# A change to a kernel

A Trainium2 kernel in raw Bass for eight cores. Each change is traced through the code before it is run; then its result is given, and at the end why.

## The inputs

From the reference program:

~~~python
D_MODEL = 1024
BATCH = 4
SEQ = 4096
DEPTH = 1
N_HEADS_A = 8
HEAD_DIM_A = 64
V_DIM_A = 2 * HEAD_DIM_A
QK_WIDTH_A = N_HEADS_A * 2 * HEAD_DIM_A
WIDTH_A = N_HEADS_A * V_DIM_A
Q_BLOCK = 128
CHUNK = 128
N_GROUPS_B = 8
GROUP_DIM_B = 128
WIDTH_B = N_GROUPS_B * GROUP_DIM_B
SECTION_SIZES = (QK_WIDTH_A, QK_WIDTH_A, WIDTH_A, WIDTH_A, WIDTH_B, WIDTH_B, WIDTH_B, D_MODEL, D_MODEL)
IN_WIDTH = 3 * QK_WIDTH_A + WIDTH_A + 3 * WIDTH_B + 2 * D_MODEL
EPS = 1e-6
SUBLN_EPS = 1e-5
NEG_INF = -1e30
def setup_inputs(seed: int = 0) -> dict:
    key = jax.random.key(seed)
    ks = jax.random.split(key, 20)
    f32 = jnp.float32
    nrm = lambda k, shp, s: jax.random.normal(k, shp, f32) * s
    return {
        "x": jax.random.normal(ks[0], (BATCH, SEQ, D_MODEL), f32),
        "norm_g": 1.0 + nrm(ks[1], (DEPTH, D_MODEL), 0.02),
        "w_in": nrm(ks[2], (DEPTH, D_MODEL, IN_WIDTH), D_MODEL ** -0.5),
        "lam_q1": nrm(ks[3], (DEPTH, HEAD_DIM_A), 0.1),
        "lam_k1": nrm(ks[4], (DEPTH, HEAD_DIM_A), 0.1),
        "lam_q2": nrm(ks[5], (DEPTH, HEAD_DIM_A), 0.1),
        "lam_k2": nrm(ks[6], (DEPTH, HEAD_DIM_A), 0.1),
        "subln_g": 1.0 + nrm(ks[7], (DEPTH, V_DIM_A), 0.02),
        "ln_b_g": 1.0 + nrm(ks[8], (DEPTH, WIDTH_B), 0.02),
        "ln_b_b": nrm(ks[9], (DEPTH, WIDTH_B), 0.02),
        "w_s": nrm(ks[10], (DEPTH, N_GROUPS_B, CHUNK, CHUNK), CHUNK ** -0.5),
        "b_s": 1.0 + nrm(ks[11], (DEPTH, N_GROUPS_B, CHUNK), 0.02),
        "w_a": nrm(ks[12], (DEPTH, WIDTH_A, D_MODEL), WIDTH_A ** -0.5),
        "w_b": nrm(ks[13], (DEPTH, WIDTH_B, D_MODEL), WIDTH_B ** -0.5),
        "w_out": nrm(ks[14], (DEPTH, D_MODEL, D_MODEL), D_MODEL ** -0.5),
        "final_g": 1.0 + nrm(ks[15], (D_MODEL,), 0.02),
    }
~~~

## The kernel

This version passes the check below. Parts that the changes do not touch are left out, as marked.

~~~python
import contextlib
import numpy as np
import ml_dtypes
import concourse.bass as bass
import concourse.mybir as mybir
from concourse.bass_utils import run_bass_kernel_spmd
F32 = mybir.dt.float32
BF16 = mybir.dt.bfloat16
I32 = mybir.dt.int32
AF = mybir.ActivationFunctionType
ALU = mybir.AluOpType
NPBF = ml_dtypes.bfloat16
D = 1024
SEQ = 4096
NB = 32
NOWN = 16
NH = 8
EPS = 1e-6
SUBLN_EPS = 1e-5
LAM_INIT = 0.8 - 0.6 * 1.0
NEG = -30000.0
VW = 130
NX = 10
NP = 4
NWB = 4
WINDOW = [2, 3, 5, 9, 16, 16, 16, 16]
C_Q, C_K, C_V, C_ZA, C_U, C_VB, C_ZB, C_GA, C_GB = [i * 1024 for i in range(9)]
NPROJ = 20
HEADS = [7, 6, 5, 4, 3, 2, 1, 0]
GRAIN = [128, 128, 256, 512, 512, 512, 512, 512]
NDJ = 16
SPAN = {128: 127, 256: 383, 512: 895}
NQUANTA = 8 * NPROJ
def head_steps(h):
    W = WINDOW[h]
# ... lines 36 to 46 left out
def bias_column(h, kind, dj):
    return (h * 3 + kind) * NDJ + dj
NBIAS = 3 * NDJ * NH
def segments(h, step):
    G, j, which, c0, c1, i_d = step
# ... lines 52 to 85 left out
def tiles():
    return [(half, tg, c4) for half in range(2) for tg in range(4) for c4 in range(4)]
def first_units():
    return [0, 1, 2, 8, 9, 10, 3, 11] + [12, 13, 14, 15] + [u for i in range(4, 8) for u in (i, 12 + i)]
def first_schedule():
    units, done, out = first_units(), 0, []
    for t in range(NB):
        groups = max(0, (t - 2) // 4)
        ready = 0
        while ready < NPROJ and (units[ready] % 4 + 4 * (4 <= units[ready] < 8 or units[ready] >= 16)) < groups:
            ready += 1
        if t >= 8:
            done = min(done + 8, 8 * ready)
        out.append(done)
    return out
# ... lines 101 to 121 left out
def build_nc():
    nc = bass.Bass("TRN2", target_bir_lowering=False)
    def din(name, shape, dt=F32):
        return nc.dram_tensor(name, list(shape), dt, kind="ExternalInput").ap()
    x_d = din("x", [SEQ, D])
    w_in_d = din("w_in", [D, 9 * D])
# ... lines 128 to 142 left out
    out_d = nc.dram_tensor("out", [NOWN * 128, D], F32, kind="ExternalOutput").ap()
# ... lines 144 to 147 left out
    def sbuf(stack, name, shape, dt):
        return stack.enter_context(nc.sbuf_tensor("sb_" + name, list(shape), dt))
    def semaphore(name):
        return es.enter_context(nc.semaphore(name))
    with es:
        psall = es.enter_context(nc.psum_tensor("psall", [128, 4096], F32))
        def bank(i):
            return psall[:, i * 512:(i + 1) * 512]
        def tbank(i):
            return bank(i).bitcast(BF16)[:, 0:1024].rearrange("p (c t) -> p c t", c=8)
# ... lines 158 to 172 left out
        fst = sbuf(es, "fst", [128, 5 * NOWN], F32)
        epsc = sbuf(es, "epsc", [128, 1], F32)
        ones = sbuf(es, "ones", [128, 128], BF16)
        with es1:
            hT_oth = sbuf(es1, "hT_oth", [128, 8, NOWN * 128], BF16)
            V, KT, QT, wQ, wK, wV = [], [], [], [], [], []
            for b_ in range(2):
                V.append(sbuf(es1, "V%d" % b_, [128, NB, VW], BF16))
                KT.append(sbuf(es1, "KT%d" % b_, [128, SEQ], BF16))
                QT.append(sbuf(es1, "QT%d" % b_, [128, NOWN * 128], BF16))
                wQ.append(sbuf(es1, "wQ%d" % b_, [128, 8, 256], BF16))
                wK.append(sbuf(es1, "wK%d" % b_, [128, 8, 256], BF16))
                wV.append(sbuf(es1, "wV%d" % b_, [128, 8, 256], BF16))
                if b_ == 0:
                    with es1a:
                        xt = [sbuf(es1a, "xt%d" % i, [128, D], F32) for i in range(NX)]
                        xs = [sbuf(es1a, "xs%d" % i, [128, D], BF16) for i in range(2)]
                        st0 = sbuf(es1a, "st0", [128, 4 * NB], F32)
                        gbc = sbuf(es1a, "gbc", [128, D], F32)
            P = [sbuf(es1, "P%d" % i, [128, 2, 512], BF16) for i in range(NP)]
# ... lines 193 to 196 left out
            tri01 = sbuf(es1, "tri01", [128, 128], F32)
            trim = sbuf(es1, "trim", [128, 128], BF16)
            bias = sbuf(es1, "bias", [128, NBIAS], F32)
            lamv = sbuf(es1, "lamv", [128, 4 * 64], F32)
            junkp = sbuf(es1, "junkp", [128, 64], F32)
        with es2:
            WB = [sbuf(es2, "wh%d" % i, [128, 8, 512], BF16) for i in range(NWB)]
            Z = sbuf(es2, "Z", [128, NOWN, D], BF16)
            YA = sbuf(es2, "YA", [128, 8, NOWN * 128], BF16)
            YB = sbuf(es2, "YB", [128, 8, NOWN * 128], BF16)
            tA = [sbuf(es2, "tA%d" % i, [128, 512], BF16) for i in range(2)]
            tB = [sbuf(es2, "tB%d" % i, [128, 512], BF16) for i in range(2)]
        MT = Z[:].rearrange("p s d -> p (s d)").rearrange("p (c t) -> p c t", c=8)
        xr = [o_n[:].rearrange("p s d -> p (s d)").bitcast(F32)[:, i * D:(i + 1) * D] for i in range(8)]
        xr += [YA[:].rearrange("p c t -> p (c t)").bitcast(F32)[:, i * D:(i + 1) * D] for i in range(8)]
        fgb = c3[:].rearrange("p g t -> p (g t)")
        s_const = semaphore("s_const")
        s_mask_c = semaphore("s_mask_c")
        s_bias = semaphore("s_bias")
        s_lamv = semaphore("s_lamv")
        s_sgc = semaphore("s_sgc")
        s_gbc = semaphore("s_gbc")
        s_x = [semaphore("s_x%d" % i) for i in range(NX)]
        s_wqkv = [[semaphore("s_w%s%d" % (c, i)) for c in "kqv"] for i in range(2)]
        s_wh = [semaphore("s_wh%d" % i) for i in range(NWB)]
        s_c2 = semaphore("s_c2")
        s_fg = semaphore("s_fg")
        s_xr = [semaphore("s_xr%d" % i) for i in range(NOWN)]
        s_out = semaphore("s_out")
        s_sq = semaphore("s_sq")
        s_ms = semaphore("s_ms")
        s_rt = semaphore("s_rt")
        s_rc = semaphore("s_rc")
        s_xs = semaphore("s_xs")
        s_tp = semaphore("s_tp")
        s_hta = semaphore("s_hta")
        s_htd = semaphore("s_htd")
        s_lamp = semaphore("s_lamp")
        s_lame = semaphore("s_lame")
        s_ssz = semaphore("s_ssz")
        s_vones = semaphore("s_vones")
        s_proj = semaphore("s_proj")
        s_pev = semaphore("s_pev")
        s_pea = semaphore("s_pea")
        s_qk = semaphore("s_qk")
        s_exp = semaphore("s_exp")
        s_pv = semaphore("s_pv")
        s_mask = semaphore("s_mask")
        s_oc = [semaphore("s_oc%d" % i) for i in range(3)]
        s_ch = semaphore("s_ch")
        s_rs = semaphore("s_rs")
        s_full = [semaphore("s_full%d" % i) for i in range(8)]
        s_empty = [semaphore("s_empty%d" % i) for i in range(8)]
        s_wsb = semaphore("s_wsb")
        s_vbs = semaphore("s_vbs")
        s_on = semaphore("s_on")
        s_vn = semaphore("s_vn")
        s_unit = semaphore("s_unit")
        s_fsq = semaphore("s_fsq")
        s_fms = semaphore("s_fms")
        s_frt = semaphore("s_frt")
        s_fo2 = semaphore("s_fo2")
        STEPS = [(p, st) for p in range(NH) for st in head_steps(HEADS[p])]
        DONE = [d for p in range(NH) for d in quanta_of(p)]
        FIRST = [sum(1 for p, _ in STEPS if p < q) for q in range(NH + 1)]
        NSTEPS = len(STEPS)
        MASKED = [sum(1 for _, s in STEPS[:n] if s[5] >= 0 and not s[2]) for n in range(NSTEPS + 1)]
        PVS = [sum(1 for _, s in STEPS[:n] if s[5] < 0 or s[2] or s[4] - s[3] > 128) for n in range(NSTEPS + 1)]
        def group_of(n):
            return 4 * STEPS[n][0] + STEPS[n][1][0]
        LAST_IN = {}
        for n, (p, (G, j, which, c0, c1, i_d)) in enumerate(STEPS):
            for i in range(c0 // 128, c1 // 128):
                for m in range(2):
                    ob = (2 * i + m) // 3
                    LAST_IN[4 * p + G, ob] = n
        USE = psum_uses()
        WSRC = [(w_in_d, C_VB), (w_in_d, C_VB + 512), (w_in_d, C_ZA), (w_in_d, C_ZA + 512),
                (w_in_d, C_U), (w_in_d, C_U + 512), (w_in_d, C_ZB), (w_in_d, C_ZB + 512),
                (w_a_d, 0), (w_in_d, C_GA), (w_a_d, 512), (w_in_d, C_GA + 512),
                (w_b_d, 0), (w_in_d, C_GB), (w_b_d, 512), (w_in_d, C_GB + 512),
                (w_out_d, 0), (w_out_d, 512)]
        LAST_OF = [("vb", hf, NOWN - 1) for hf in range(2)]
        LAST_OF += [(job, half, 3, 3) for job in ("za", "u", "zb") for half in range(2)]
        LAST_OF += [("g", br, half, 3, 3) for br in range(2) for half in range(2)]
        JOB_OF = [0, 1, 2, 3, 4, 5, 6, 7, 8, 8, 9, 9, 10, 10, 11, 11, 12, 12]
        def hT_blk(bi):
            return (hT_own, bi) if bi < NOWN else (hT_oth, bi - NOWN)
        def oreg(i, m):
            r = 2 * i + m
            return psall[:, (4 + r // 3) * 512 + (r % 3) * VW:(4 + r // 3) * 512 + (r % 3 + 1) * VW], r // 3
        FIRST_UNITS = first_units()
        def evicted(p, u):
            return NPROJ // 2 + NPROJ * (p - 1) + u + 1
        def full(eng, key):
            b, used = USE[key]
            eng.wait_ge(s_full[b], used + 1)
        def emptied(eng, key):
            b, used = USE[key]
            eng.wait_ge(s_empty[b], used + 1)
        def gate_read(eng, a):
            if a < 32:
                eng.wait_ge(s_unit, a + 1)
            else:
                br, n = divmod(a - 32, 32)
                emptied(eng, ("y", br) + tiles()[n])
        def ht_done(eng, t):
            if t % 2 == 0:
                eng.wait_ge(s_hta, t // 2 + 1)
            else:
                eng.wait_ge(s_htd, t // 2 + 1)
        def sp_program():
            e = nc.sync
            for t in range(NB):
                if t == 1:
                    e.dma_start(out=gbc[:], in_=ng_d[:].partition_broadcast(128)).then_inc(s_gbc, 16)
                    e.dma_start(out=ident[:], in_=ident_d[:, :]).then_inc(s_const, 16)
                if t == NX:
                    e.dma_start(out=sgc[:], in_=sgc_d[:, :]).then_inc(s_sgc, 16)
                    e.dma_start(out=lamv[:], in_=lam_d[:].partition_broadcast(128)).then_inc(s_lamv, 16)
                    e.dma_start(out=trim[:], in_=tri_d[:, :]).then_inc(s_mask_c, 16)
                    e.dma_start(out=bias[:], in_=bias_d[:, :]).then_inc(s_bias, 16)
                if t >= NX:
                    e.wait_ge(s_xs, t - NX + 1)
                e.dma_start(out=xt[t % NX][:], in_=x_d[t * 128:(t + 1) * 128, :]).then_inc(s_x[t % NX], 16)
            e.dma_start(out=wst[:], in_=wst_d.rearrange("g s t -> s g t")).then_inc(s_c2, 16)
            e.dma_start(out=tri01[:], in_=tri01_d[:, :]).then_inc(s_c2, 16)
# ... lines 324 to 326 left out
            full(e, ("ya", NOWN - 1))
            for s in range(8):
                e.dma_start(out=xr[s], in_=x_d[s * 128:(s + 1) * 128, :]).then_inc(s_xr[s], 16)
            e.wait_ge(s_unit, 32)
            e.dma_start(out=fgb, in_=fg_d[:].partition_broadcast(128)).then_inc(s_fg, 16)
            full(e, ("y", 0, 1, 3, 3))
            for s in range(8, NOWN):
                e.dma_start(out=xr[s], in_=x_d[s * 128:(s + 1) * 128, :]).then_inc(s_xr[s], 16)
            for s in range(NOWN):
                for hf in range(2):
                    e.wait_ge(s_fo2, 2 * s + hf + 1)
                    e.dma_start(out=out_d[s * 128:(s + 1) * 128, hf * 512:(hf + 1) * 512],
                                in_=xr[s][:, hf * 512:(hf + 1) * 512]).then_inc(s_out, 16)
            e.wait_ge(s_out, 16 * 2 * NOWN)
        def pool_program():
            e = nc.gpsimd
            def v_ones(b_):
                e.memset(V[b_][:, :, 128:129], 1.0).then_inc(s_vones, 1)
                e.memset(V[b_][:, :, 129:130], 0.0).then_inc(s_vones, 1)
            def pair_weights(pp):
                hp = HEADS[2 * pp] // 2
                for wt, c0, s_w in ((wK, C_K, 0), (wQ, C_Q, 1), (wV, C_V, 2)):
                    e.dma_start(out=wt[pp % 2][:], in_=w_in_d[:, c0 + hp * 256:c0 + (hp + 1) * 256].rearrange(
                        "(dc p) c -> p dc c", p=128)).then_inc(s_wqkv[pp % 2][s_w], 16)
            def gate_weights(n, ch):
                src, c0 = WSRC[n]
                e.dma_start(out=WB[n % NWB][:, :, ch * 256:(ch + 1) * 256],
                            in_=src[:, c0 + ch * 256:c0 + (ch + 1) * 256].rearrange(
                                "(dc p) c -> p dc c", p=128)).then_inc(s_wh[n % NWB], 16)
            v_ones(0)
            e.wait_ge(s_x[0], 16)
            pair_weights(0)
            e.wait_ge(s_hta, NOWN)
            e.wait_ge(s_htd, NOWN)
            v_ones(1)
            pair_weights(1)
            e.wait_ge(s_mask_c, 16)
            step_weights = 0
            for n, (p, (G, j, which, c0, c1, i_d)) in enumerate(STEPS):
                if n == FIRST[p] and p in (2, 4):
                    e.wait_ge(s_proj, NPROJ * p)
                    pair_weights(p // 2 + 1)
                if p == NH - 1 and step_weights < 8:
                    if step_weights == 0:
                        e.wait_ge(s_proj, NPROJ * NH)
                    gate_weights(step_weights // 2, step_weights % 2)
                    step_weights += 1
                if i_d >= 0 and not which:
                    e.wait_ge(s_exp, n + 1)
                    blk = P[n % NP][:, :, c0:c0 + 128]
                    e.tensor_tensor(out=blk, in0=blk, in1=trim[:, :].unsqueeze(1).to_broadcast([128, 2, 128]),
                                    op=ALU.mult).then_inc(s_mask, 1)
            for n in range(NWB, len(WSRC)):
                full(e, LAST_OF[JOB_OF[n - NWB]])
                for ch in range(2):
                    gate_weights(n, ch)
        def pe_program():
            e = nc.tensor
            def transposes(t):
                e.wait_ge(s_xs, t + 1)
                if t >= 4:
                    ht_done(e, t - 4)
                for dc in range(8):
                    mm = e.transpose(tbank(t % 4)[:, dc, :], xs[t % 2][:, dc * 128:(dc + 1) * 128], ident[:])
                mm.then_inc(s_tp, 1)
            def quantum(p, k):
                u, q = divmod(k, 8)
                b = 7
                if p == 0:
                    i = u
                    u = FIRST_UNITS[i]
                    b = 4 + i % 4
                    if q == 0 and i >= 4:
                        e.wait_ge(s_pea if i % 2 else s_pev, (i - 4) // 2 + 1)
                    if q == 0:
                        for t in range(4 * (u % 4), 4 * (u % 4) + 4):
                            ht_done(e, t + NOWN * (4 <= u < 8 or u >= 16))
                elif q == 0:
                    e.wait_ge(s_pev, evicted(p, u) - 1)
                w0 = HEADS[p] % 2 * 128
                wi = p // 2 % 2
                if q == 0 and p % 2 == 0 and u in (0, 8, 12):
                    e.wait_ge(s_wqkv[wi][{0: 0, 8: 1, 12: 2}[u]], 16 * (p // 4 + 1))
                if u < 12:
                    wt = wK[wi] if u < 8 else wQ[wi]
                    tg = u if u < 8 else u - 8
                    ht = hT_own if tg < 4 else hT_oth
                    lo = (tg % 4) * 512
                    mm = e.matmul(bank(b), lhsT=wt[:, q, w0:w0 + 128], rhs=ht[:, q, lo:lo + 512],
                                  start=(q == 0), stop=(q == 7))
                else:
                    b4 = q // 2
                    ht, lb = hT_blk((u - 12) * 4 + b4)
                    for dc in range(4 * (q % 2), 4 * (q % 2) + 4):
                        mm = e.matmul(bank(b)[:, b4 * 128:(b4 + 1) * 128], lhsT=ht[:, dc, lb * 128:(lb + 1) * 128],
                                      rhs=wV[wi][:, dc, w0:w0 + 128], start=(dc == 0), stop=(dc == 7))
                if q == 7:
                    mm.then_inc(s_proj, 1)
            def qk(n):
                p, (G, j, which, c0, c1, i_d) = STEPS[n]
                bi = NOWN * which + j
                if n == 0:
                    e.wait_ge(s_pev, NPROJ // 2)
                    e.wait_ge(s_pea, NPROJ // 2)
                elif n == FIRST[p]:
                    e.wait_ge(s_pev, evicted(p, 11))
                if n >= 2:
                    e.wait_ge(s_exp, n - 1)
                for m in range(2):
                    S = bank(2 * (n % 2) + m)
                    mm = e.matmul(S[:, c0:c1], lhsT=KT[p % 2][64 * m:64 * m + 64, bi * 128:(bi + 1) * 128],
                                  rhs=QT[p % 2][64 * m:64 * m + 64, G * 512 + c0:G * 512 + c1], start=True, stop=True)
                mm.then_inc(s_qk, 1)
            begun = set()
            def pv_block(n, i):
                p, (G, j, which, c0, c1, i_d) = STEPS[n]
                g = 4 * p + G
                for m in range(2):
                    reg, ob = oreg(i, m)
                    first = (g, ob) not in begun
                    begun.add((g, ob))
                    if g and first:
                        e.wait_ge(s_oc[ob], g)
                    mm = e.matmul(reg, lhsT=P[n % NP][:, m, i * 128:(i + 1) * 128], rhs=V[p % 2][:, NOWN * which + j, :],
                                  start=first, stop=False, skip_group_check=True)
                return mm
            def pv(n):
                p, (G, j, which, c0, c1, i_d) = STEPS[n]
                if n == 0:
                    e.wait_ge(s_vones, 2)
                elif n == FIRST[p]:
                    e.wait_ge(s_vones, 4)
                    e.wait_ge(s_pev, evicted(p, 19))
                if which and i_d >= 0:
                    e.wait_ge(s_mask, MASKED[n])
                    mm = pv_block(n - 1, i_d)
                if PVS[n + 1] > PVS[n]:
                    e.wait_ge(s_exp, n + 1)
                for i in range(c0 // 128, c1 // 128):
                    if which or i != i_d:
                        mm = pv_block(n, i)
                if PVS[n + 1] > PVS[n]:
                    mm.then_inc(s_pv, 1)
            e.wait_ge(s_const, 16)
            sched = first_schedule()
            for t in range(NB):
                transposes(t)
                for k in range(sched[t - 1] if t else 0, sched[t]):
                    quantum(0, k)
            for k in range(sched[-1], NQUANTA):
                quantum(0, k)
            qk(0)
            for n in range(NSTEPS):
                p = STEPS[n][0]
                if n + 1 < NSTEPS:
                    qk(n + 1)
                quanta = range(DONE[n - 1] if n > FIRST[p] else 0, DONE[n])
                late = len(quanta) and quanta[0] % 8 == 0
                if late:
                    pv(n)
# ... lines 487 to 490 left out
            def ready(key):
                b, used = USE[key]
                if used:
                    e.wait_ge(s_empty[b], used)
                elif 4 <= b < 7:
                    e.wait_ge(s_oc[b - 4], 4 * NH)
                return b
            def channel_major(key, wt, srcT, c4, tg):
                b = ready(key)
                for dc in range(8):
                    mm = e.matmul(bank(b), lhsT=wt[:, dc, c4 * 128:(c4 + 1) * 128],
                                  rhs=srcT[:, dc, tg * 512:(tg + 1) * 512], start=(dc == 0), stop=(dc == 7))
                mm.then_inc(s_full[b], 1)
            e.wait_ge(s_exp, NSTEPS)
            e.wait_ge(s_pev, evicted(NH - 1, NPROJ - 1))
            e.wait_ge(s_wsb, 1)
            for hf in range(2):
                b = ready(("rw", hf))
                e.matmul(bank(b), lhsT=ones[:], rhs=wsb[:, 4 * hf:4 * hf + 4, :], start=True, stop=True
                         ).then_inc(s_full[b], 1)
            for hf in range(2):
                e.wait_ge(s_wh[hf], 32)
                for s in range(NOWN):
                    b = ready(("vb", hf, s))
                    for dc in range(8):
                        mm = e.matmul(bank(b), lhsT=hT_own[:, dc, s * 128:(s + 1) * 128], rhs=WB[hf][:, dc, :],
                                      start=(dc == 0), stop=(dc == 7))
                    mm.then_inc(s_full[b], 1)
            for half, tg, c4 in tiles():
                if tg == 0 and c4 == 0:
                    e.wait_ge(s_wh[2 + half], 32)
                channel_major(("za", half, tg, c4), WB[2 + half], hT_own, c4, tg)
            for n, (half, tg, c4) in enumerate(tiles()):
                if tg == 0 and c4 == 0:
                    e.wait_ge(s_wh[half], 64)
                channel_major(("u", half, tg, c4), WB[half], hT_own, c4, tg)
# ... lines 527 to 533 left out
            for half, tg, c4 in tiles():
                if tg == 0 and c4 == 0:
                    e.wait_ge(s_wh[2 + half], 64)
                channel_major(("zb", half, tg, c4), WB[2 + half], hT_own, c4, tg)
# ... lines 538 to 540 left out
                for i in range(4):
                    mm = e.matmul(bank(b)[:, i * 128:(i + 1) * 128], lhsT=Z[:, 4 * tg + i, g * 128:(g + 1) * 128],
                                  rhs=wsb[:, g, :], start=True, stop=True)
                mm.then_inc(s_full[b], 1)
            for br in range(2):
                srcT = YB if br else YA
                for half, tg, c4 in tiles():
                    wy = 2 * half
                    if tg == 0 and c4 == 0:
                        e.wait_ge(s_wh[wy], 32 * (3 + br))
                        e.wait_ge(s_wh[wy + 1], 32 * (3 + br))
                    if half == 0 and c4 == 0:
                        if br:
                            e.wait_ge(s_unit, 16 + 4 * tg + 4)
                        else:
                            for s in range(4 * tg, 4 * tg + 4):
                                emptied(e, ("ya", s))
                    channel_major(("y", br, half, tg, c4), WB[wy], srcT, c4, tg)
                    channel_major(("g", br, half, tg, c4), WB[wy + 1], hT_own, c4, tg)
            e.wait_ge(s_wh[0], 160)
            e.wait_ge(s_wh[1], 160)
            for s in range(NOWN):
                e.wait_ge(s_unit, 32 + 16 + 4 * (s // 4) + 4)
                for hf in range(2):
                    b = ready(("out", hf, s))
                    for ec in range(8):
                        mm = e.matmul(bank(b), lhsT=MT[:, ec, s * 128:(s + 1) * 128], rhs=WB[hf][:, ec, :],
                                      start=(ec == 0), stop=(ec == 7))
                    mm.then_inc(s_full[b], 1)
        def act_program():
            e = nc.scalar
            def square(t):
                c4 = 4 * t
                e.wait_ge(s_x[t % NX], 16 * (t // NX + 1))
                if t:
                    e.wait_ge(s_sq, t)
                e.activation(out=junk[:], in_=xt[t % NX][:], func=AF.Square,
                             accum_out=st0[:, c4:c4 + 1]).then_inc(s_sq, 1)
            def root(t):
                c4 = 4 * t
                e.wait_ge(s_ms, t + 1)
                e.activation(out=st0[:, c4 + 2:c4 + 3], in_=st0[:, c4 + 1:c4 + 2], func=AF.Sqrt).then_inc(s_rt, 1)
            def evict(t):
                e.wait_ge(s_tp, t + 1)
                ht, lb = hT_blk(t)
                e.activation(out=ht[:, :, lb * 128:(lb + 1) * 128], in_=tbank(t % 4),
                             func=AF.Copy).then_inc(s_hta, 1)
            def proj_evict(i):
                u = FIRST_UNITS[i]
                e.wait_ge(s_proj, i + 1)
                if u < 12:
                    dst = KT if u < 8 else QT
                    lo = u * 512 if u < 8 else (u - 8) * 512
                    ins = e.activation(out=dst[0][:, lo:lo + 512], in_=bank(4 + i % 4), func=AF.Copy)
                else:
                    vg = u - 12
                    ins = e.activation(out=V[0][:, vg * 4:(vg + 1) * 4, 0:128],
                                       in_=bank(4 + i % 4).rearrange("p (b e) -> p b e", b=4), func=AF.Copy)
                ins.then_inc(s_pea, 1)
            sched = first_schedule()
            done = 0
            for i in range(NB + 4):
                if i < NB:
                    square(i)
                if 0 <= i - 1 < NB:
                    root(i - 1)
                if 0 <= i - 3 < NB and (i - 3) % 2 == 0:
                    evict(i - 3)
                units = sched[i - 4] // 8 if i >= 4 else 0
                for k in range(done, units):
                    if k % 2:
# ... lines 612 to 617 left out
            e.wait_ge(s_lamp, 2)
            e.activation(out=lamw[:, 2:4], in_=lamw[:, 0:2], func=AF.Exp).then_inc(s_lame, 1)
            e.wait_ge(s_bias, 16)
            for n, (p, step) in enumerate(STEPS):
# ... lines 622 to 624 left out
                S = psall[:, (n % 2) * 1024:(n % 2 + 1) * 1024].rearrange("p (m n) -> p m n", m=2)
                for a, b, col in segments(HEADS[p], step):
                    ex = e.activation(out=P[n % NP][:, :, a:b], in_=S[:, :, a:b], func=AF.Exp, scale=0.125,
                                      bias=bias[:, col:col + 1])
                ex.then_inc(s_exp, 1)
            for hf in range(2):
                for s in range(NOWN):
                    b, used = USE[("vb", hf, s)]
                    c1 = 2 * s + hf
                    e.wait_ge(s_full[b], used + 1)
                    e.activation(out=Z[:, s, hf * 512:(hf + 1) * 512], in_=bank(b), func=AF.Gelu_apprx_tanh,
                                 accum_out=lst[:, c1:c1 + 1]).then_inc(s_empty[b], 1)
            e.wait_ge(s_rs, 1)
            for job, dst, func in (("za", YA, AF.Silu), ("u", YB, AF.Gelu_apprx_tanh)):
                for half, tg, c4 in tiles():
                    b, used = USE[(job, half, tg, c4)]
                    e.wait_ge(s_full[b], used + 1)
                    e.activation(out=dst[:, half * 4 + c4, tg * 512:(tg + 1) * 512], in_=bank(b),
                                 func=func).then_inc(s_empty[b], 1)
            a = 0
            for key, func in [(("zb",) + x, AF.Silu) for x in tiles()] + [
                    (("g", br) + x, AF.Sigmoid) for br in range(2) for x in tiles()]:
                b, used = USE[key]
                e.wait_ge(s_full[b], used + 1)
                if a >= 2:
                    gate_read(e, a - 2)
                e.activation(out=tA[a % 2][:], in_=bank(b), func=func).then_inc(s_empty[b], 1)
                a += 1
            def final_root(s):
                e.wait_ge(s_fms, s + 1)
                e.activation(out=fst[:, 5 * s + 3:5 * s + 4], in_=fst[:, 5 * s + 2:5 * s + 3], func=AF.Sqrt,
                             scale=1.0 / D, bias=epsc[:, 0:1]).then_inc(s_frt, 1)
            for s in range(NOWN):
                for hf in range(2):
                    emptied(e, ("out", hf, s))
                    if s or hf:
                        e.wait_ge(s_fsq, 2 * s + hf)
                    e.activation(out=junk[:, 0:512], in_=xr[s][:, hf * 512:(hf + 1) * 512], func=AF.Square,
                                 accum_out=fst[:, 5 * s + hf:5 * s + hf + 1]).then_inc(s_fsq, 1)
                if s:
                    final_root(s - 1)
            final_root(NOWN - 1)
        def dve_program():
            e = nc.vector
            steps = [0]
            def then_next(ins):
                steps[0] += 1
                ins.then_inc(s_ch, 1)
                e.wait_ge(s_ch, steps[0])
            def rsqrt_magic(xin, yout, tmp):
                then_next(e.tensor_scalar(out=yout.bitcast(I32), in0=xin.bitcast(I32), scalar1=1, scalar2=None,
                                          op0=ALU.arith_shift_right))
                then_next(e.tensor_scalar(out=yout.bitcast(I32), in0=yout.bitcast(I32), scalar1=-1,
                                          scalar2=0x5f3759df, op0=ALU.mult, op1=ALU.add))
                for _ in range(3):
                    then_next(e.tensor_tensor(out=tmp, in0=yout, in1=yout, op=ALU.mult))
                    then_next(e.tensor_tensor(out=tmp, in0=tmp, in1=xin, op=ALU.mult))
                    then_next(e.tensor_scalar(out=tmp, in0=tmp, scalar1=-0.5, scalar2=1.5, op0=ALU.mult, op1=ALU.add))
                    then_next(e.tensor_tensor(out=yout, in0=yout, in1=tmp, op=ALU.mult))
            then_next(e.memset(ss_all[:], 0.0))
            then_next(e.memset(lst[:], 0.0))
            then_next(e.memset(fst[:], 0.0))
            then_next(e.memset(epsc[:], EPS))
            then_next(e.memset(ones[:], 1.0))
            e.wait_ge(s_gbc, 16)
            def mean_square(t):
                c4 = 4 * t
                e.wait_ge(s_sq, t + 1)
                e.tensor_scalar(out=st0[:, c4 + 1:c4 + 2], in0=st0[:, c4:c4 + 1], scalar1=1.0 / D, scalar2=EPS,
                                op0=ALU.mult, op1=ALU.add).then_inc(s_ms, 1)
            def normalize(t):
                c4 = 4 * t
                e.wait_ge(s_rt, t + 1)
                e.reciprocal(out=st0[:, c4 + 3:c4 + 4], in_=st0[:, c4 + 2:c4 + 3]).then_inc(s_rc, 1)
                e.wait_ge(s_rc, t + 1)
                if t >= 2:
                    e.wait_ge(s_tp, t - 1)
                e.scalar_tensor_tensor(out=xs[t % 2][:], in0=xt[t % NX][:], scalar=st0[:, c4 + 3:c4 + 4], in1=gbc[:],
                                       op0=ALU.mult, op1=ALU.mult).then_inc(s_xs, 1)
            def evict(t):
                e.wait_ge(s_tp, t + 1)
                ht, lb = hT_blk(t)
                e.tensor_copy(out=ht[:, :, lb * 128:(lb + 1) * 128], in_=tbank(t % 4)).then_inc(s_htd, 1)
            def proj_evict(p, u):
                b = 7
                e.wait_ge(s_proj, NPROJ * p + u + 1)
                if p == 0:
                    b = 4 + u % 4
                    u = FIRST_UNITS[u]
                if u < 12:
                    dst = KT if u < 8 else QT
                    lo = u * 512 if u < 8 else (u - 8) * 512
                    e.tensor_copy(out=dst[p % 2][:, lo:lo + 512], in_=bank(b)).then_inc(s_pev, 1)
                else:
                    vg = u - 12
                    e.tensor_copy(out=V[p % 2][:, vg * 4:(vg + 1) * 4, 0:128],
                                  in_=bank(b).rearrange("p (b e) -> p b e", b=4)).then_inc(s_pev, 1)
            def out_copy(g, ob, n):
                e.wait_ge(s_pv, PVS[n + 1])
                k = 2 if ob == 2 else 3
                e.tensor_copy(out=fo[g % 2][:, 3 * ob:3 * ob + k, :].rearrange("p r e -> p (r e)"),
                              in_=psall[:, (4 + ob) * 512:(4 + ob) * 512 + k * VW]).then_inc(s_oc[ob], 1)
            NPIECES = 7
            def finalize(g, k):
                h, G = HEADS[g // 4], g % 4
                maps = fo[g % 2][:].rearrange("p (i m) e -> p i m e", m=2)
                if k == 0:
                    for ob in range(3):
                        e.wait_ge(s_oc[ob], g + 1)
                    then_next(e.reciprocal(out=rl[:, 0:8], in_=fo[g % 2][:, :, 128]))
                rr = rl[:, 0:8].rearrange("p (i m) -> p i m", m=2)
                o_g = o_n[:, 4 * G:4 * G + 4, h * 128:(h + 1) * 128]
                if k == 1:
                    then_next(e.tensor_scalar(out=rl[:, 8:12], in0=rr[:, :, 1], scalar1=neglam[:, 0:1], scalar2=None,
                                              op0=ALU.mult))
                if k == 2:
                    e.tensor_tensor(out=fin[0][:], in0=maps[:, :, 0, 0:128],
                                    in1=rr[:, :, 0:1].to_broadcast([128, 4, 128]), op=ALU.mult)
                if k == 3:
                    then_next(e.tensor_tensor(out=fin[1][:], in0=maps[:, :, 1, 0:128],
                                              in1=rl[:, 8:12].unsqueeze(2).to_broadcast([128, 4, 128]), op=ALU.mult))
                if k == 4:
                    then_next(e.tensor_tensor(out=o_g, in0=fin[0][:], in1=fin[1][:], op=ALU.add))
                if k == 5:
                    then_next(e.tensor_tensor(out=fin[0][:], in0=o_g, in1=o_g, op=ALU.mult))
                if k == 6:
                    ss = ss_all[:].rearrange("p (s h) -> p s h", h=NH)
                    then_next(e.reduce_sum(out=ss[:, 4 * G:4 * G + 4, h:h + 1], in_=fin[0][:], axis=mybir.AxisListType.X))
            sched = first_schedule()
            done = 0
            for i in range(NB + 4):
                if 0 <= i - 1 < NB:
                    mean_square(i - 1)
                if 0 <= i - 2 < NB:
                    normalize(i - 2)
                if 0 <= i - 3 < NB and (i - 3) % 2 == 1:
                    evict(i - 3)
                if i == 24:
                    e.wait_ge(s_lamv, 16)
                    e.scalar_tensor_tensor(out=junkp[:, 0:64], in0=lamv[:, 0:64], scalar=1.0, in1=lamv[:, 64:128], op0=ALU.mult,
                                           op1=ALU.mult, accum_out=lamw[:, 0:1]).then_inc(s_lamp, 1)
                    e.wait_ge(s_lamp, 1)
                    e.scalar_tensor_tensor(out=junkp[:, 0:64], in0=lamv[:, 128:192], scalar=1.0, in1=lamv[:, 192:256],
                                           op0=ALU.mult, op1=ALU.mult, accum_out=lamw[:, 1:2]).then_inc(s_lamp, 1)
                units = sched[i - 4] // 8 if i >= 4 else 0
                for k in range(done, units):
                    if k % 2 == 0:
                        proj_evict(0, k)
                done = units
            for k in range(done, NPROJ):
                if k % 2 == 0:
                    proj_evict(0, k)
            e.wait_ge(s_hta, NOWN)
            e.wait_ge(s_lame, 1)
            then_next(e.tensor_tensor(out=lamw[:, 4:5], in0=lamw[:, 3:4], in1=lamw[:, 2:3], op=ALU.subtract))
            then_next(e.tensor_scalar(out=neglam[:], in0=lamw[:, 4:5], scalar1=-LAM_INIT, scalar2=None, op0=ALU.add))
            e.wait_ge(s_sgc, 16)
            then_next(e.tensor_scalar(out=sgc[:], in0=sgc[:], scalar1=1.0 - LAM_INIT, scalar2=None, op0=ALU.mult))
# ... lines 783 to 786 left out
            for n in range(NSTEPS):
                p = STEPS[n][0]
                g = group_of(n)
                for u in range(DONE[n - 1] // 8 if n > FIRST[p] else 0, DONE[n] // 8):
                    if p + 1 < NH:
                        proj_evict(p + 1, u)
# ... lines 793 to 806 left out
            then_next(e.tensor_scalar(out=ss_all[:], in0=ss_all[:], scalar1=1.0 / 128, scalar2=SUBLN_EPS, op0=ALU.mult,
                                      op1=ALU.add))
            rsqrt_magic(ss_all[:], rs_all[:], rs_tmp[:])
            e.memset(tB[0][:], 0.0).then_inc(s_rs, 1)
# ... lines 811 to 813 left out
            for hf in range(2):
                b, used = USE[("rw", hf)]
                e.wait_ge(s_full[b], used + 1)
                for g in range(4 * hf, 4 * hf + 4):
                    ins = e.scalar_tensor_tensor(out=c3[:, g, :], in0=bank(b)[:, g % 4 * 128:(g % 4 + 1) * 128],
                                                 scalar=lnb[:, g:g + 1], in1=c3[:, g, :], op0=ALU.mult, op1=ALU.add)
                ins.then_inc(s_empty[b], 1)
            for hf in range(2):
                for s in range(NOWN):
# ... lines 823 to 827 left out
                    if hf == 0:
                        o_s = o_n[:, s, :].rearrange("p (h e) -> p h e", h=NH)
                        rsb = rs_all[:, s * NH:(s + 1) * NH].unsqueeze(2).to_broadcast([128, NH, 128])
                        e.tensor_tensor(out=o_s, in0=o_s, in1=rsb, op=ALU.mult).then_inc(s_on, 1)
            then_next(e.tensor_tensor(out=mean, in0=s1v[:, :, 0], in1=s1v[:, :, 1], op=ALU.add))
            then_next(e.tensor_scalar(out=mean, in0=mean, scalar1=1.0 / D, scalar2=None, op0=ALU.mult))
            then_next(e.tensor_tensor(out=var, in0=s2v[:, :, 0], in1=s2v[:, :, 1], op=ALU.add))
            then_next(e.tensor_scalar(out=var, in0=var, scalar1=1.0 / D, scalar2=EPS, op0=ALU.mult, op1=ALU.add))
            then_next(e.tensor_tensor(out=tmp, in0=mean, in1=mean, op=ALU.mult))
            then_next(e.tensor_tensor(out=var, in0=var, in1=tmp, op=ALU.subtract))
# ... lines 838 to 840 left out
            for s in range(NOWN):
                e.tensor_scalar(out=Z[:, s, :], in0=Z[:, s, :], scalar1=lst[:, 96 + s:97 + s],
                                scalar2=lst[:, 112 + s:113 + s], op0=ALU.mult, op1=ALU.add).then_inc(s_vn, 1)
            for s in range(NOWN):
                if s % 4 == 0:
# ... lines 846 to 851 left out
            for a, (half, tg, c4) in enumerate(tiles()):
# ... lines 853 to 856 left out
                e.scalar_tensor_tensor(out=tB[0][:].rearrange("p (i t) -> p i t", i=4),
                                       in0=bank(b).rearrange("p (i t) -> p i t", i=4), scalar=lng[:, g:g + 1],
                                       in1=c3g, op0=ALU.mult, op1=ALU.add).then_inc(s_empty[b], 1)
                emptied(e, ("mix", half, tg, c4))
                y_t = YB[:, g, tg * 512:(tg + 1) * 512]
# ... lines 862 to 868 left out
            for br in range(2):
                for half, tg, c4 in tiles():
# ... lines 871 to 876 left out
                    else:
# ... lines 878 to 883 left out
                        emptied(e, ("y", 0, half, tg, c4))
                        e.tensor_tensor(out=m_t, in0=tB[n % 2][:], in1=m_t, op=ALU.add).then_inc(s_unit, 1)
                    a += 1
            def final_scale(s):
                e.wait_ge(s_frt, s + 1)
                then_next(e.reciprocal(out=fst[:, 5 * s + 4:5 * s + 5], in_=fst[:, 5 * s + 3:5 * s + 4]))
                for hf in range(2):
                    xh = xr[s][:, hf * 512:(hf + 1) * 512]
                    e.scalar_tensor_tensor(out=xh, in0=xh, scalar=fst[:, 5 * s + 4:5 * s + 5],
                                           in1=fgb[:, hf * 512:(hf + 1) * 512], op0=ALU.mult,
                                           op1=ALU.mult).then_inc(s_fo2, 1)
            e.wait_ge(s_fg, 16)
            for s in range(NOWN + 2):
                if 0 < s <= NOWN:
                    e.wait_ge(s_fsq, 2 * s)
                    e.tensor_tensor(out=fst[:, 5 * s - 3:5 * s - 2], in0=fst[:, 5 * s - 5:5 * s - 4],
                                    in1=fst[:, 5 * s - 4:5 * s - 3], op=ALU.add).then_inc(s_fms, 1)
                if s < NOWN:
                    e.wait_ge(s_xr[s], 16)
                    for hf in range(2):
                        b, used = USE[("out", hf, s)]
                        e.wait_ge(s_full[b], used + 1)
                        xh = xr[s][:, hf * 512:(hf + 1) * 512]
                        e.tensor_tensor(out=xh, in0=xh, in1=bank(b), op=ALU.add).then_inc(s_empty[b], 1)
                if s == NOWN:
                    final_scale(s - 2)
# ... lines 910 to 918 left out
def _core_order(p):
    own = [2 * s + p for s in range(NOWN)]
    oth = [2 * s + 1 - p for s in range(NOWN)]
    return own, oth
# ... lines 923 to 948 left out
        bias = np.zeros((128, NBIAS), f32)
# ... lines 950 to 962 left out
def assemble(results):
    out = np.zeros((4, SEQ, D), np.float32)
    for c in range(8):
        b, p = c // 2, c % 2
        own, _ = _core_order(p)
        r = np.asarray(results[c]["out"]).reshape(NOWN, 128, D)
        ov = out[b].reshape(NB, 128, D)
        for s, blk in enumerate(own):
            ov[blk] = r[s]
    return out
def kernel(**inputs):
    nc = build_nc()
    in_maps = make_in_maps(**inputs)
    res = run_bass_kernel_spmd(nc, in_maps, core_ids=list(range(8)))
    return assemble(res.results)
~~~

## The check

Each version is built for the chip and then run in the instruction-level simulator with its race detector on. The run must end, and the outputs must be finite and agree with the reference within bounds. A version can fail by a data race, a semaphore race, a deadlock, NaN or inf, wrong values, a read of memory that it has not written, or a refusal by the build. The simulator fills memory that was never written with NaN and refuses most reads of bytes that still belong to an earlier tile. The race detector takes semaphore waits and drains, with what follows from them, as order. Queue order serves between TensorE's matmuls and transposes, except in the row-tile case below; on another engine it does not order a compute instruction's write after an earlier compute instruction's read, whatever the distance. It also counts as data races, when nothing orders them, two engines on one PSUM bank and 32-partition quadrant, reads included; two matmuls from different row tiles of one tiling mode into one bank and quadrant; and two Pool instructions in which different Q7 cores both read or both write the same 16 partitions, the cores being counted from each operand's start partition. A wait on an engine's compute instruction covers its earlier compute instructions. Most reads of SBUF or PSUM bytes last written under another tensor's name are refused, padding included.

## Change 1, to the kernel above

~~~diff
--- before.py
+++ after.py
@@ -218,13 +218,14 @@
         s_gbc = semaphore("s_gbc")
         s_x = [semaphore("s_x%d" % i) for i in range(NX)]
         s_wqkv = [[semaphore("s_w%s%d" % (c, i)) for c in "kqv"] for i in range(2)]
+        s_second = [semaphore("s_second%s" % c) for c in "kqv"]
         s_wh = [semaphore("s_wh%d" % i) for i in range(NWB)]
         s_c2 = semaphore("s_c2")
         s_fg = semaphore("s_fg")
         s_xr = [semaphore("s_xr%d" % i) for i in range(NOWN)]
         s_out = semaphore("s_out")
         s_sq = semaphore("s_sq")
-        s_ms = semaphore("s_ms")
+        s_eps = semaphore("s_eps")
         s_rt = semaphore("s_rt")
         s_rc = semaphore("s_rc")
         s_xs = semaphore("s_xs")
@@ -348,6 +349,12 @@
                 for wt, c0, s_w in ((wK, C_K, 0), (wQ, C_Q, 1), (wV, C_V, 2)):
                     e.dma_start(out=wt[pp % 2][:], in_=w_in_d[:, c0 + hp * 256:c0 + (hp + 1) * 256].rearrange(
                         "(dc p) c -> p dc c", p=128)).then_inc(s_wqkv[pp % 2][s_w], 16)
+            def first_weights(i, second):
+                h = HEADS[1 if second else 0]
+                w0 = h % 2 * 128
+                wt, c0 = ((wK, C_K), (wQ, C_Q), (wV, C_V))[i]
+                e.dma_start(out=wt[0][:, :, w0:w0 + 128], in_=w_in_d[:, c0 + h * 128:c0 + (h + 1) * 128].rearrange(
+                    "(dc p) c -> p dc c", p=128)).then_inc(s_second[i] if second else s_wqkv[0][i], 16)
             def gate_weights(n, ch):
                 src, c0 = WSRC[n]
                 e.dma_start(out=WB[n % NWB][:, :, ch * 256:(ch + 1) * 256],
@@ -355,7 +362,14 @@
                                 "(dc p) c -> p dc c", p=128)).then_inc(s_wh[n % NWB], 16)
             v_ones(0)
             e.wait_ge(s_x[0], 16)
-            pair_weights(0)
+            first_weights(0, False)
+            e.wait_ge(s_x[3], 16)
+            first_weights(1, False)
+            e.wait_ge(s_x[6], 16)
+            first_weights(2, False)
+            for i in range(3):
+                e.wait_ge(s_xs, 12 + 5 * i)
+                first_weights(i, True)
             e.wait_ge(s_hta, NOWN)
             e.wait_ge(s_htd, NOWN)
             v_ones(1)
@@ -407,6 +421,8 @@
                 wi = p // 2 % 2
                 if q == 0 and p % 2 == 0 and u in (0, 8, 12):
                     e.wait_ge(s_wqkv[wi][{0: 0, 8: 1, 12: 2}[u]], 16 * (p // 4 + 1))
+                if q == 0 and p == 1 and u in (0, 8, 12):
+                    e.wait_ge(s_second[{0: 0, 8: 1, 12: 2}[u]], 16)
                 if u < 12:
                     wt = wK[wi] if u < 8 else wQ[wi]
                     tg = u if u < 8 else u - 8
@@ -578,8 +594,11 @@
                              accum_out=st0[:, c4:c4 + 1]).then_inc(s_sq, 1)
             def root(t):
                 c4 = 4 * t
-                e.wait_ge(s_ms, t + 1)
-                e.activation(out=st0[:, c4 + 2:c4 + 3], in_=st0[:, c4 + 1:c4 + 2], func=AF.Sqrt).then_inc(s_rt, 1)
+                if t == 0:
+                    e.wait_ge(s_eps, 1)
+                e.wait_ge(s_sq, t + 1)
+                e.activation(out=st0[:, c4 + 2:c4 + 3], in_=st0[:, c4:c4 + 1], func=AF.Sqrt, scale=1.0 / D,
+                             bias=epsc[:, 0:1]).then_inc(s_rt, 1)
             def evict(t):
                 e.wait_ge(s_tp, t + 1)
                 ht, lb = hT_blk(t)
@@ -684,14 +703,9 @@
             then_next(e.memset(ss_all[:], 0.0))
             then_next(e.memset(lst[:], 0.0))
             then_next(e.memset(fst[:], 0.0))
-            then_next(e.memset(epsc[:], EPS))
+            e.memset(epsc[:], EPS).then_inc(s_eps, 1)
             then_next(e.memset(ones[:], 1.0))
             e.wait_ge(s_gbc, 16)
-            def mean_square(t):
-                c4 = 4 * t
-                e.wait_ge(s_sq, t + 1)
-                e.tensor_scalar(out=st0[:, c4 + 1:c4 + 2], in0=st0[:, c4:c4 + 1], scalar1=1.0 / D, scalar2=EPS,
-                                op0=ALU.mult, op1=ALU.add).then_inc(s_ms, 1)
             def normalize(t):
                 c4 = 4 * t
                 e.wait_ge(s_rt, t + 1)
@@ -753,8 +767,6 @@
             sched = first_schedule()
             done = 0
             for i in range(NB + 4):
-                if 0 <= i - 1 < NB:
-                    mean_square(i - 1)
                 if 0 <= i - 2 < NB:
                     normalize(i - 2)
                 if 0 <= i - 3 < NB and (i - 3) % 2 == 1:
~~~

### Trace

1. Hunks in order.
- Semaphores: adds `s_second` (3) and `s_eps`; removes `s_ms`.
- Pool: `first_weights(i, second)` DMAs a half-width slice into `wK[0]`, `wQ[0]` or `wV[0]`.
- Pool: `pair_weights(0)` becomes six half loads behind waits on `s_x[0]`, `s_x[3]`, `s_x[6]` and `s_xs` at 12, 17, 22.
- PE: `quantum` gains a wait on `s_second` for p == 1, u in (0, 8, 12).
- ACT: `root` waits `s_eps` once and `s_sq`, reads `st0` column c4 directly, with scale 1/D and bias `epsc`.
- DVE: the `epsc` memset increments `s_eps` instead of chaining; `mean_square` and its calls go.

2. Semaphore count. The printed list comes to about 94, and the net growth is 3. The Trainium skill's overview gives 256 per NeuronCore. No printed line still uses `s_ms`; `s_fms` is a separate name. Some lines of `act_program` and `sp_program` are left out and are not guessed at. No SBUF is added.

3. Indices of `first_weights`. HEADS[0] = 7: w0 = 128, source columns c0+896..c0+1024. HEADS[1] = 6: w0 = 0, source c0+768..c0+896. The old `pair_weights(0)` had hp = 3 and loaded c0+768..c0+1024 into 0..256, so each column lands where it did. `quantum` uses `w0 = HEADS[p] % 2 * 128`: 128 for p = 0, 0 for p = 1. The DMA casts F32 to BF16 and is issued from Pool, which is the software path that the Trainium skill's page on DMA requires for a cast. Shapes are [128, 8, 128] on both sides, with dim 0 as the partitions.

4. Does every PE read of the first half have a wait? For p = 0, FIRST_UNITS = 0,1,2,8,9,10,3,11,12,... The first K unit is 0, the first Q unit 8, the first V unit 12. Each waits `s_wqkv[0][i] >= 16`, which is now met by the half load of head 7 alone. Later K units follow unit 0 on the same queue. Closed.

5. Does every PE read of the second half have one? For p = 1 the unit order is natural (0..19): unit 0 waits `s_second[0]`, 8 waits `[1]`, 12 waits `[2]`, each to 16, from one DMA apiece. The index map 0/8/12 to 0/1/2 matches the tuple order K, Q, V in `first_weights`. The existing test `p % 2 == 0` skips p = 1, so the new line is the needed one. The body that calls `quantum` for the next head is partly left out, but the wait sits within `quantum` itself.

6. Could the second-half DMA race with PE reads at p = 0? It writes columns 0:128 of each 256-wide row; PE reads 128:256. The bytes are disjoint. Are these buffers shared with `xt`? `wQ[0]`, `wK[0]`, `wV[0]` are allocated before the `es1a` tensors and stay live with them, so no alias.

7. Reload of slot 0. At p == 2 Pool waits `s_proj >= 40` and runs `pair_weights(2)` over all of `wt[0]`. By then PE has finished p = 0 and p = 1, having waited both on `s_wqkv[0][i]` at 16 and on `s_second[i]`. The overwrite follows both half loads and their reads. The `s_wqkv[0][i]` total becomes 32, and p = 4 waits 16*(4//4+1) = 32. Still consistent: one increment of 16 from the first half, 16 from pair 2.

8. Can Pool's new waits hang? `s_x[3]` and `s_x[6]` belong to tiles below NX, which SP issues with no wait. All first halves are therefore issued without needing PE. `s_xs` reaches 32; 12, 17 and 22 need transposes through t = 9, 14, 19, and the quanta between them need only first-half weights and `hT`. No quantum of p = 0 needs `s_second`. No cycle.

9. Could a later increment confuse `s_x[3] >= 16`? Tile 13 reuses it after `s_xs >= 4`, which follows normalize(3), root(3), square(3), and square(3) waited for the first 16. Thus the two DMAs on that semaphore are never in flight together, and 16 means tile 3 landed. For `s_xs`, increments come from one engine in order, and SP already waits on intermediate values.

10. ACT `root`. At i = 1: square(1) waits `s_sq >= 1`, then root(0) waits `s_eps >= 1` and `s_sq >= 1`. At i = 17, root(16) waits 17, which square(17) waited for just before. At i = 32, root(31) waits 32, from square(31). The same-engine read of the accumulator output, which the Trainium skill's Vector page warns can be stale without a semaphore, is covered by this wait. Value: sqrt(ss/1024 + 1e-6), equal to the old two steps. Scale immediate with a [128,1] bias is what `final_root` uses; both are SBUF fp32.

11. `epsc`. DVE writes it once and raises `s_eps` on that memset; it happens before `s_gbc` is awaited, so no delay cycle. `steps[0]` counts only `then_next` calls, so omitting one leaves `s_ch` and its target equal. `final_root` reads `epsc` after root(0) waited.

12. Orders that passed through `mean_square`. normalize(t) waits `s_rt >= t+1`; root(t) had waited `s_sq >= t+1`, and square(t) had waited for the x DMA. So DVE's read of `xt` follows the DMA, and the tile's overwrite after `s_xs` follows square's read. `st0` column c4+1 is now neither written nor read; c4+2 and c4+3 keep their writers.

13. Reuse of `es1a` bytes. Pool's `v_ones(1)` waits `s_hta` and `s_htd` at 16. The last DVE evict, t = 31, follows transposes(31), normalize(31), root(31) and square(31), so every access to `xt`, `xs`, `st0` and `gbc` is finished. No longer chain was lost with `s_ms`.

14. Weighing. Nothing found stays open. The riskiest new access is PE's read of columns 0:128 for head 6, closed by `e.wait_ge(s_second[{0: 0, 8: 1, 12: 2}[u]], 16)`; next is the direct accumulator read, closed by `e.wait_ge(s_sq, t + 1)`. The forecast is that the version passes, with small doubt for left-out lines.

Verdict before the run: it passes the check (chance of passing: 93 in 100).

### Result

The version passed the check. It also gave the right result on a Trainium2 chip.

## Why change 1 passed

A near version failed with a semaphore race:

~~~text
SemaphoreRace: Pool (I-204) increments semaphore 117:s_wq0 from 16 to 32 and is not ordered after PE (I-728)'s wait for it >= 16, which can be met by Pool (I-198) (incremented it to 16) and also by this update: on hardware the wait may pass after either.
~~~

From that version to this one:

~~~diff
--- before.py
+++ after.py
@@ -219,4 +219,5 @@
         s_x = [semaphore("s_x%d" % i) for i in range(NX)]
         s_wqkv = [[semaphore("s_w%s%d" % (c, i)) for c in "kqv"] for i in range(2)]
+        s_second = [semaphore("s_second%s" % c) for c in "kqv"]
         s_wh = [semaphore("s_wh%d" % i) for i in range(NWB)]
         s_c2 = semaphore("s_c2")
@@ -354,5 +355,5 @@
                 wt, c0 = ((wK, C_K), (wQ, C_Q), (wV, C_V))[i]
                 e.dma_start(out=wt[0][:, :, w0:w0 + 128], in_=w_in_d[:, c0 + h * 128:c0 + (h + 1) * 128].rearrange(
-                    "(dc p) c -> p dc c", p=128)).then_inc(s_wqkv[0][i], 16)
+                    "(dc p) c -> p dc c", p=128)).then_inc(s_second[i] if second else s_wqkv[0][i], 16)
             def gate_weights(n, ch):
                 src, c0 = WSRC[n]
@@ -419,6 +420,8 @@
                 w0 = HEADS[p] % 2 * 128
                 wi = p // 2 % 2
-                if q == 0 and u in (0, 8, 12) and (p % 2 == 0 or p == 1):
-                    e.wait_ge(s_wqkv[wi][{0: 0, 8: 1, 12: 2}[u]], 16 * (p // 4 + 1 + (wi == 0 and p > 0)))
+                if q == 0 and p % 2 == 0 and u in (0, 8, 12):
+                    e.wait_ge(s_wqkv[wi][{0: 0, 8: 1, 12: 2}[u]], 16 * (p // 4 + 1))
+                if q == 0 and p == 1 and u in (0, 8, 12):
+                    e.wait_ge(s_second[{0: 0, 8: 1, 12: 2}[u]], 16)
                 if u < 12:
                     wt = wK[wi] if u < 8 else wQ[wi]
~~~

The likeliest break was one semaphore for both half loads of a weight. In the near version the second half also raised `s_wqkv[0][i]`. The message names `s_wq0`: I-204 takes it from 16 to 32, unordered after PE's I-728 wait for 16, which I-198 was meant to meet.

The code shows why Q. Its second load waits `s_xs` at 17, which needs transposes(14); nothing on that path waits for the first Q load to land. PE first waits for Q at unit 8, `FIRST_UNITS[3]`, quantum 24, issued after transposes(15) because `sched[14]` is 24. For K, `s_xs` 12 needs transposes(9), issued after the K wait at t = 8, so that pair is ordered. V is likely exposed as Q is: quantum 64 comes at t = 20, while `s_xs` 22 needs only transposes(19).

Here `then_inc(s_second[i] if second else s_wqkv[0][i], 16)` gives each load its own count, and p = 1 waits on `s_second`. The next rise of `s_wqkv[0][i]`, by `pair_weights(2)`, follows `e.wait_ge(s_proj, NPROJ * p)` at 40, after PE's earlier waits. The rule is the message's.

The trace in hindsight. Steps 5 and 7 decided it: "one DMA apiece" for `s_second`, and the `s_wqkv[0][i]` total of 32 reached only after `s_proj` 40. The recount agrees: 94 semaphores before, net growth 3, and transposes 9, 14 and 19 behind `s_xs` 12, 17 and 22. Step 8's "need only first-half weights and `hT`" is too narrow: from `FIRST_UNITS[4]` on, a unit's first quantum also waits `s_pev` or `s_pea`. Those evictions wait on no second-half load, so there is still no cycle. Step 8 used those transposes only against a hang. Steps 2 and 5 touch left-out lines; the build and run settle that no hidden line needs `s_ms`. The chip run also gave the right result.

To carry over. When one DMA load is split into two on the same semaphore, check that every wait meant for the first is ordered before the second load's increment, comparing issue points trip by trip, or that the second load is issued only after the first has landed, as tile 13's load on `s_x[3]` is in step 9; otherwise give the second its own semaphore, or let the wait ask for the total of both, as PE's waits on `s_wh` do for the two half loads of `gate_weights`.
